# A change to a kernel

A Trainium2 kernel in raw Bass. Each change is traced through the code before it is run; then its result is given, and at the end why.

## The inputs

From the reference program:

~~~python
D_MODEL = 1024
BATCH = 1
SEQ = 256
DEPTH = 2
CHUNK = 64
EPS = 1e-6
GM_WIDTH = 1024
GM_GROUPS = 4
GM_BLOCK = 128
MLA_HEADS = 8
MLA_NOPE = 128
MLA_ROPE = 64
MLA_VDIM = 128
MLA_QK_DIM = MLA_NOPE + MLA_ROPE
MLA_Q_RANK = 384
MLA_KV_RANK = 256
MLA_WIDTH = MLA_HEADS * MLA_VDIM
ROPE_THETA = 10000.0
Q_BLOCK = 128
LRU_WIDTH = 1280
LRU_BLOCKS = 16
LRU_BW = LRU_WIDTH // LRU_BLOCKS
LRU_C = 8.0
CONV_W = 4
IN_SIZES = (GM_WIDTH, GM_WIDTH, GM_WIDTH, MLA_Q_RANK, MLA_KV_RANK, MLA_ROPE, MLA_WIDTH,
            LRU_WIDTH, LRU_WIDTH, D_MODEL, D_MODEL, D_MODEL)
N_IN = sum(IN_SIZES)
N_A = DEPTH // 2
N_B = DEPTH - N_A
POOL_WINDOWS = (2, 4, 8, 16)
POOL_GROUP = D_MODEL // len(POOL_WINDOWS)
N_HEADS = 16
HEAD_DIM = 64
N_KV_GROUPS = 4
HEADS_PER_GROUP = N_HEADS // N_KV_GROUPS
CMP_STRIDE = 16
CMP_LEN = 2 * CMP_STRIDE
CMP_HIDDEN = 128
SLC_BLOCK = 64
N_SELECT = 16
WINDOW = 512
Q_BLOCK_2 = 64
N_BRANCH = 3
ROPE_THETA_2 = 500000.0
ROT_DIM = HEAD_DIM // 4
D_FF = 2816
def setup_inputs(seed=0):
    out = dict(first_inputs(seed))
    for name, value in second_inputs(seed + 1).items():
        if name != "x":
            out[name + "_2"] = value
    return out
def setup_inputs(seed=0):
    import zlib
    import numpy as np
    out = dict(_drawn_inputs(seed))
    spreads = {}
    factors = {'gm_ln_g': 4.464,
     'gm_ln_b': 4.127,
     'gm_bs': 3.979,
     'mla_q_norm_g': 8.0,
     'mla_kv_norm_g': 8.0,
     'lru_b_a': 42.332,
     'lru_b_x': 24.612,
     'norm_kv_2': 8.0,
     'cmp_pos_k_2': 8.0,
     'cmp_pos_v_2': 4.129,
     'ffn_conv_b_2': 4.882,
     'norm_ple_2': 8.0}
    for name, (base, spread) in spreads.items():
        noise = np.random.default_rng([zlib.crc32(name.encode()), seed]).standard_normal(out[name].shape)
        drawn = base * np.exp(spread * noise) if base else spread * noise
        out[name] = __import__('jax').numpy.asarray(drawn.astype(out[name].dtype))
    for name, factor in factors.items():
        out[name] = (out[name] * factor).astype(out[name].dtype)
    return out
~~~

## The kernel

This version passes the check below. Parts that the changes do not touch are left out, as marked.

~~~python
import math
from collections import defaultdict
from contextlib import ExitStack
import numpy as np
import concourse.bass as bass
from concourse import mybir
F32 = mybir.dt.float32
F32R = mybir.dt.float32r
I32 = mybir.dt.int32
ACT = mybir.ActivationFunctionType
ALU = mybir.AluOpType
AX = mybir.AxisListType
P = 128
D = 1024
TOK = 256
TT = TOK // P
KT = D // P
# ... lines 18 to 20 left out
GM_GROUPS = 4
QR, KVR, ROPE, NOPE, VD, HEADS = 384, 256, 64, 128, 128, 8
QKD = NOPE + ROPE
LRU = 1280
LT = LRU // P
# ... lines 26 to 42 left out
FT = FF // P
# ... lines 44 to 131 left out
LAYER_ROWS = (("pre", KT), ("post", KT), ("qn", 3), ("kvn", 2), ("cw", CONV1 * LT), ("cb", LT),
              ("ba", LT), ("bx", LT), ("lam", LT))
# ... lines 134 to 152 left out
    def given(self, key, k=1):
        self.n[key] += k
        return k
    def taken(self, key, k=1):
        self.n[key] += k
        return self.n[key]
    def bank(self, ring, j=0):
        return (self.n[ring] + j) % 4 + (0 if ring == "J" else 4)
    def turn(self, ring, j=0):
        return (self.n[ring] + j) // 4 + 1
    def go(self, key, k):
        self.n[key] += k
def program(nc, slots, ins, out):
    ctx = ExitStack()
    with ctx:
# ... lines 168 to 177 left out
        def kb(n):
            return (None, [P, 256 * n], F32)
# ... lines 180 to 185 left out
        w_hi = [sb(f"w_hi{b}", [P, PIECE], F32R) for b in range(RING)]
        landing = overlay([(f"raw{b}", [P, PIECE], F32) for b in range(RING)])
        raw = [landing[f"raw{b}"] for b in range(RING)]
        w_lo = [sb(f"w_lo{b}", [P, PIECE], F32R) for b in range(RING)]
        rs = sb("rs", [P, TOK])
        cell = sb("cell", [P, 1])
        sink = sb("sink", [P, 1])
        hf = sb("hf", [P, 2, TOK])
        decay = sb("decay", [P, L, LT])
        dt1 = sb("dt1", [P, 4, L, LT])
        sm = sb("sm", [P, 4, 16])
        ln = sb("ln", [P, 8])
        o = overlay(
            [("R", [P, LT, TOK], F32), ("I", [P, LT, TOK], F32),
             ("cqv", [P, 5, TOK], F32), ("c_hi", [P, 5, TOK], F32R), ("c_lo", [P, 5, TOK], F32R),
             ("wg", [P, 2, 2, len(PAIRS), P], F32), ("kr", [P, TOK], F32), kb(1),
             ("q", [P, HEADS, TOK], F32), ("qr", [P, 4, TOK], F32), ("kn", [P, HEADS, TOK], F32),
             ("vm", [P, TT, HEADS * VD], F32), ("krz", [P, 2, TOK], F32), ("xc", [P, LT, TOK], F32),
             ("zc", [P, LT, TOK], F32)],
            [kb(20), ("S1", [P, HEADS, TOK], F32), ("S0", [P, HEADS, P], F32), ("p0T", [P, HEADS, P], F32),
# ... lines 206 to 215 stand in the diff
             ("hu", [P, KT, TOK], F32)],
            [(None, [P, 9, TOK], F32), ("p_hi", [P, L * 2, TOK], F32R), ("p_lo", [P, L * 2, TOK], F32R), kb(3),
             (None, [P, KT, TOK], F32),
             ("y2_hi", [P, FT, TOK], F32R), ("y2_lo", [P, FT, TOK], F32R), ("ua", [P, 2, TOK], F32),
             ("ug", [P, 2, TOK], F32), ("sg", [P, 2, TOK], F32)],
            [("p_in", [P, L, TT, 256], F32), ("pf", [P, L * 2, TOK], F32)],
            [("cos2", [P, TOK], F32), ("sin2", [P, TOK], F32), ("vsw", [P, TT, 2, 256], F32), ("gt", [P, TT, 48], F32),
             ("nm", [P, 2, 16], F32), ("sums", [P, 2, 16], F32), ("rg", [P, 2, 16], F32), ("cm", [P, 32], F32),
             ("pb", [P, 2], F32), ("kcz", [P, 2, NG, 16], F32)],
            [kb(17), ("ident_r", [P, P], F32R), ("causal_r", [P, P], F32R), ("rtmp", [P, 2, TOK], F32),
             ("om", [P, 2, TT, 256], F32), ("otmp", [P, 2, 256], F32), ("Tc", [P, TT, NH, 16], F32)],
            [kb(28), ("q2", [P, KT, TOK], F32), ("kr2", [P, 4, TOK], F32), ("kz", [P, 2, 4, 2, TOK], F32),
             ("h2_hi", [P, KT, TOK], F32R), ("h2_lo", [P, KT, TOK], F32R), ("gtT", [P, TOK], F32), ("tcT", [P, NG, TOK], F32),
             kb(1), ("w1", [P, 2, 16, P], F32), ("cc", [P, 2, 4, TOK], F32), ("w2", [P, 2, P], F32), ("ge", [P, 4, 60], F32),
             ("kcd", [P, 64], F32), ("posi", [P, TOK], I32), ("ang", [P, 4, TOK], F32), ("vcz", [P, NG, 256], F32)],
            [kb(56), ("t1T", [P, 4, 4, P], F32), ("t0T", [P, 4, 2, P], F32)],
            [kb(78), ("T1", [P, 2, 4, 2, TOK], F32), ("T0", [P, 2, 4, 2, P], F32)],
            [kb(102), (None, [P, 816], F32), ("TcP", [P, TT, NH, 32], F32)],
        )
        ps = [ctx.enter_context(nc.psum_tensor(f"bank{b}", [P, 512], F32)) for b in range(8)]
        sems = {n: ctx.enter_context(nc.semaphore(n)) for n in (
            [f"raw_full{b}" for b in range(RING)] + ["hi_done", "w_split", "w_begun"]
            + [f"full{b}" for b in range(8)] + [f"free{b}" for b in range(8)]
            + ["const_in", "x_in", "rows_zero", "rows_in", "par_ready", "x_ready", "sq", "mean_sq", "rstd", "hf_ready",
               "h_hi_done", "h_ready", "act_part", "dve_step", "act_step", "conv_ready", "cq_raw", "cq_f", "c_hi_done",
               "c_ready", "ms_c", "rstd_c", "kr_raw", "kr_ready", "qr_raw", "q_ready", "kv_ready", "gate_zero",
               "gate_in", "gate_used", "attn_dead", "s_ready", "p_exp", "p_ready", "pT_ready", "zb_ready", "y_f",
               "y_hi_done", "y_ready", "yc_f", "yc_hi_done", "yc_ready", "ln_sq", "ln_rstd", "m_hi_done", "v_ready", "ln_in", "ws_in", "wsT_ready", "vn_ready", "u_dead", "ln_part",
# ... lines 244 to 248 left out
        full, free = ([sems[f"{k}{b}"] for b in range(8)] for k in ("full", "free"))
        c = {k: cst[:, a:b] for k, (a, b) in CONST.items()}
        R, I, cqv, c_hi, c_lo, wg = o["R"], o["I"], o["cqv"], o["c_hi"], o["c_lo"], o["wg"]
        q, qr, kn, vm, kr, krz, xc, zc = o["q"], o["qr"], o["kn"], o["vm"], o["kr"], o["krz"], o["xc"], o["zc"]
        S1, S0, p0T, p1T, zb, yb_hi, yb_lo = (o[k] for k in ("S1", "S0", "p0T", "p1T", "zb", "yb_hi", "yb_lo"))
        vT, lng, lnb, uz, yc_hi, yc_lo = (o[k] for k in ("vT", "lng", "lnb", "uz", "yc_hi", "yc_lo"))
        rec = o["rec"]
        G, ya_hi, ya_lo, ws, wsT, bs = (o[k] for k in ("G", "ya_hi", "ya_lo", "ws", "wsT", "bs"))
# ... lines 257 to 276 left out
        def _(sp):
# ... lines 278 to 302 left out
            for l in range(L):
# ... lines 304 to 316 left out
                def square(label, t, c0):
                    for i in range(2):
                        for j in range(2):
                            load(j, rows_of(t, l, 0, KT, i * 2 * SW + (c0 + j * SW), SW))
                        w.go("S", 2)
                square("zb", w_in, COL_ZB)
                square("v", w_in, COL_V)
# ... lines 324 to 327 left out
                square("ga", w_in, COL_GA)
                square("a", ins["w_proj_a"], 0)
                square("gb", w_in, COL_GB)
                square("b", ins["w_proj_b"], 0)
                square("gc", w_in, COL_GC)
# ... lines 333 to 336 left out
                square("out", ins["w_out"], 0)
# ... lines 338 to 379 left out
        def _(pool):
# ... lines 381 to 415 left out
            for l in range(L):
# ... lines 417 to 429 left out
                pool.dma_start(ws[:, :, :], ins["gm_ws"][bass.ds(l, 1)].rearrange("a g i j -> i (a g) j"))\
                    .then_inc(sems["ws_in"], 16)
                pool.dma_start(bs[:, :, :].rearrange("p g j -> p (g j)"),
# ... lines 433 to 449 left out
        def _(pe):
# ... lines 451 to 465 left out
            def features(j, job, cols, act, k0=0, start=True, stop=True, ready=None, tiles=KT,
                         only=(0, 1), last_use=True, width=P):
                slot = w.n["S"] + j
                k_tiles, n = SLOTS[slot]
                hi, lo = act
                banks = [w.bank("J", job + t) for t in range(len(cols))]
                if start:
                    for t, bank in enumerate(banks):
                        pe.wait_ge(free[bank], w.turn("J", job + t))
                parts = [(half, k, ka) for half, (ka, kb) in enumerate(halves(k_tiles)) if half in only
                         for k in range(ka, kb)]
                for half, k, ka in parts:
                    if k == ka:
                        b = half_ready(slot, half)
                    if ready:
                        pe.wait_ge(sems[ready], w.value(ready, k0 + k + 1 - tiles))
                    for t, col in enumerate(cols):
                        mm = three(ps[banks[t]][0:width, 0:TOK], col(w_hi[b], k - ka, n), col(w_lo[b], k - ka, n),
                                   hi[:, k0 + k, :], lo[:, k0 + k, :],
                                   start and k == parts[0][1], stop and k == parts[-1][1],
                                   last_use and k == ka and t == 0)
                        if k == parts[-1][1] and stop:
                            mm.then_inc(sems[f"full{banks[t]}"], 1)
            def queries(j, job):
                slot = w.n["S"] + j
                for half, n in ((0, 2), (1, 1)):
# ... lines 492 to 495 left out
                    for k in range(3):
                        for t, bank in enumerate(banks):
                            at = (k * n + t) * P
                            mm = three(acc(bank), w_hi[b][:, at:at + P], w_lo[b][:, at:at + P],
                                       c_hi[:, k, :], c_lo[:, k, :], k == 0, k == 2, k == 0 and t == 0)
                            if k == 2:
                                mm.then_inc(sems[f"full{bank}"], 1)
            def tokens(j, job, act):
# ... lines 504 to 508 left out
                for half, (ka, kb) in enumerate(halves(k_tiles)):
                    b = half_ready(slot, half)
                    for k in range(ka, kb):
# ... lines 512 to 537 left out
            def keys_values(j, job, act):
                slot = w.n["S"] + j
                bs_ = [half_ready(slot, half) for half in range(2)]
                hi, lo = ([t[b][:, :].rearrange("p (h n) -> p h n", h=4) for b in bs_] for t in (w_hi, w_lo))
                for t in range(4):
                    bank = w.bank("J", job + t)
                    pe.wait_ge(free[bank], w.turn("J", job + t))
                    for k in range(2):
                        mm = three(acc(bank), hi[k][:, t, 0:NOPE], lo[k][:, t, 0:NOPE],
                                   act[0][:, k, :], act[1][:, k, :], k == 0, k == 1)
                    mm.then_inc(sems[f"full{bank}"], 1)
                for t in range(TT):
                    bank = w.bank("J", job + 4 + t)
                    pe.wait_ge(free[bank], w.turn("J", job + 4 + t))
                    for k in range(2):
                        mm = three(ps[bank][:, :], act[0][:, k, t * P:(t + 1) * P], act[1][:, k, t * P:(t + 1) * P],
                                   hi[k][:, :, NOPE:2 * P], lo[k][:, :, NOPE:2 * P], k == 0, k == 1, t == TT - 1)
                    mm.then_inc(sems[f"full{bank}"], 1)
            h = (h_hi, h_lo)
            TWO = [plain(0), plain(P)]
# ... lines 558 to 564 left out
            for l in range(L):
                norm_sum(G, KT, 2)
                w.go("h_ready", KT)
                for i in range(5):
                    features(0, 0, TWO, h, ready="h_ready")
                    features(1, 2, TWO, h)
                    w.go("S", 2), w.go("J", 4)
                features(0, 0, TWO, h)
                features(1, 2, [plain(0)], h)
                features(2, 3, TWO, h)
                features(3, 5, [plain(0, 64)], h, width=64)
                for job, t0, n in ((6, 0, 3), (7, 3, 2)):
                    b = w.bank("J", job)
                    pe.wait_ge(free[b], w.turn("J", job))
                    pe.wait_ge(sems["cq_raw"], w.taken("cq_raw", n))
                    for t in range(n):
                        mm = pe.matmul(acc(b), c["ones"], m[:, t0 + t, :], start=(t == 0), stop=(t == n - 1))
                    mm.then_inc(sems[f"full{b}"], 1)
                pe.wait_ge(sems["conv_ready"], w.taken("conv_ready", LT))
                pe.wait_ge(sems["gate_in"], w.taken("gate_in", 16 * 2 * len(gate_pieces())))
                for t in range(LT):
                    rep, o_ = t // 5, t % 5
                    near = [(n, i_) for n, (oo, i_) in enumerate(PAIRS) if oo == o_]
                    for g in range(2):
                        b = side()
                        for n, (pair, i_) in enumerate(near):
                            mm = pe.matmul(acc(b), wg[:, g, rep, pair, :], xc[:, 5 * rep + i_, :],
                                           start=(n == 0), stop=(n == len(near) - 1))
                        filled(mm, b)
                b = side()
                pe.wait_ge(free[w.bank("J", 5)], w.turn("J", 5) + 1)
                filled(pe.matmul(acc(b), c["swap1"], kr[:, :], start=True, stop=True), b)
                w.go("S", 4), w.go("J", 8)
# ... lines 598 to 611 stand in the diff
                    pe.wait_ge(free[w.bank("J", -j)], w.turn("J", -j) + 1)
                for j in range(4):
                    b = side()
                    for n in range(2):
                        hd = 2 * j + n
                        pe.matmul(ps[b][:, n * TOK:(n + 1) * TOK], q[:, hd, P:TOK], kn[:, hd, :], start=True, stop=False)
                        mm = pe.matmul(ps[b][:, n * TOK:(n + 1) * TOK], qr[:, j, P:TOK],
                                       krz[:, n, :], start=False, stop=True)
                    filled(mm, b)
                for j in range(2):
                    b = side()
                    for n in range(4):
                        hd = 4 * j + n
                        pe.matmul(ps[b][:, n * P:(n + 1) * P], q[:, hd, 0:P], kn[:, hd, 0:P], start=True, stop=False)
                        mm = pe.matmul(ps[b][:, n * P:(n + 1) * P], qr[:, hd // 2, 0:P],
                                       krz[:, hd % 2, 0:P], start=False, stop=True)
                    filled(mm, b)
                def square(label, act, ready=None):
                    for i in range(2):
                        for j in range(2):
                            features(j, 2 * j, TWO, act, ready=None if j else ready)
                        w.go("S", 2), w.go("J", 4)
                square("zb", h)
# ... lines 635 to 649 left out
                                           start=(k == 0), stop=(k == TT - 1))
                        filled(mm, b)
                turn_pair(0)
                turn_pair(1)
                pe.wait_ge(free[w.bank("K", -3)], w.turn("K", -3) + 1)
                pe.wait_ge(free[w.bank("K", -4)], w.turn("K", -4) + 1)
                pv(0, 2)
                turn_pair(2)
                pv(1, 4)
                turn_pair(3)
                pv(2, 4)
                pv(3, 3)
                pe.drain().then_inc(sems["attn_dead"], w.given("attn_dead"))
                for i in range(2):
                    for j in range(2):
                        tokens(j, 2 * j, h)
                    w.go("S", 2), w.go("J", 4)
                pe.wait_ge(sems["ws_in"], w.taken("ws_in", 32))
                transposes([ws[:, g, :] for g in range(GM_GROUPS)])
                for i in range(4):
# ... lines 670 to 675 stand in the diff
                    b = side()
                    for n in range(TT):
# ... lines 678 to 684 stand in the diff
                square("b", (yb_hi, yb_lo))
                pe.drain().then_inc(sems["b_used"], w.given("b_used"))
                square("gc", h)
                w.go("yc_ready", LT)
                for i in range(2):
                    for j in range(2):
                        ready = None if j else "yc_ready"
                        features(2 * j, 2 * j, TWO, (yc_hi, yc_lo), stop=False, ready=ready, tiles=LT)
                        features(2 * j + 1, 2 * j, TWO, (yc_hi, yc_lo), k0=5, start=False, ready=ready, tiles=LT)
                    w.go("S", 4), w.go("J", 4)
                w.go("m_ready", KT)
                square("out", h, "m_ready")
                norm_sum(G, KT, KT)
            w.go("f_ready", 2)
            norm_sum(G, KT, 2)
            pe.wait_ge(sems["p_in_done"], 16)
            for l in range(L):
                transposes([p_in[:, l, t, f * P:(f + 1) * P] for f in range(2) for t in range(TT)])
            pe.wait_ge(sems["u_ready"], w.taken("u_ready", KT))
            def pooled(g):
# ... lines 705 to 717 left out
            def ffn(l):
                norm_sum(G, KT, 4 if l else 2)
                w.go("h_ready", KT)
                for i in range(FT // 2):
                    features(0, 0, TWO, h, ready="h_ready")
                    features(1, 2, TWO, h)
                    w.go("S", 2), w.go("J", 4)
                w.go("f_ready", FT)
                for i in range(2):
                    for j in range(2):
                        for k, n in enumerate((8, 8, 6)):
                            features(3 * j + k, 2 * j, TWO, (y2_hi, y2_lo), k0=8 * k, start=k == 0, stop=k == 2,
                                     ready=None if j else "f_ready", tiles=FT)
# ... lines 731 to 733 left out
                for n in range(2):
                    features(0, 4 * n, [plain((4 * n + t) * P) for t in range(4)],
# ... lines 736 to 738 left out
                square("ple", h, "h_ready")
# ... lines 740 to 757 left out
            for j in range(4):
                features(j, 2 * j, TWO, h, ready=None if j else "h_ready")
# ... lines 760 to 777 left out
            features(0, 0, [plain(0, 48)], h2, width=48)
# ... lines 779 to 788 left out
            def query(g):
                features(g, 2 * g, TWO, h2)
# ... lines 791 to 923 left out
        def _(act):
            w = Walk(act, "act")
            def hi(j, half, ahead=2):
                slot = w.n["S"] + j + ahead
                if slot < len(SLOTS):
                    piece, b, size = piece_of(slot, half)
                    act.wait_ge(sems[f"raw_full{b}"], landed(piece))
                    act.copy(w_hi[b][:, 0:size], raw[b][:, 0:size]).then_inc(sems["hi_done"], 1)
# ... lines 932 to 942 left out
            def norm(src, squares_ready=False):
# ... lines 944 to 949 left out
                act.activation(rs[:, :], rs[:, :], ACT.Sqrt).then_inc(sems["rstd"], w.given("rstd"))
            def split_h():
                for t in range(KT):
                    act.wait_ge(sems["hf_ready"], w.taken("hf_ready"))
                    act.copy(h_hi[:, t, :], hf[:, t % 2, :]).then_inc(sems["h_hi_done"], w.given("h_hi_done"))
            act.wait_ge(sems["const_in"], 16)
            act.copy(sink[:, :], c["ones"][:, 0:1])
# ... lines 957 to 963 left out
            def root(i, tile0):
                t = dyn(i, 1, tile0)
                act.wait_ge(sems["sqrt_ask"], w.taken("sqrt_ask"))
                act.activation(R[:, t, :], R[:, t, :], ACT.Sqrt).then_inc(sems["sqrt_done"], w.given("sqrt_done"))
            def high_yc(i, tile0):
                t = dyn(i, 1, tile0)
                act.wait_ge(sems["yc_f"], w.taken("yc_f"))
                act.copy(yc_hi[:, t, :], R[:, t, :]).then_inc(sems["yc_hi_done"], w.given("yc_hi_done"))
            for l in range(L):
# ... lines 973 to 975 left out
                for i in range(5):
                    for n in range(2):
                        hi(0, n)
                        first_of("J", n, xc[:, dyn(i, 2, n), :], ACT.Identity,
                                 bias=par[:, bass.ds(l * P + (i * 2 + (ROW["cb"] + n)), 1)],
                                 scale=par[:, bass.ds(l * P + (i * 2 + (ROW["cw"] + 3 * LT + n)), 1)])
                    for n in range(2):
                        hi(1, n)
                        first_of("J", 2 + n, zc[:, dyn(i, 2, n), :], ACT.Sigmoid)
                    w.go("S", 2), w.go("J", 4)
                job = 0
                for j, nt in enumerate((2, 1, 2)):
                    for n in range(2):
                        hi(j, n)
                    for n in range(nt):
                        b = w.bank("J", job)
                        act.wait_ge(full[b], w.turn("J", job))
                        act.activation(m[:, job, :], acc(b), ACT.Square).then_inc(sems["cq_raw"], w.given("cq_raw"))
                        evac("J", job, cqv[:, job, :])
                        job += 1
                hi(3, 0)
                hi(3, 1)
                b = w.bank("J", 5)
# ... lines 999 to 1010 stand in the diff
                        ins_ = act.activation(dst[:, t, :], acc(b), ACT.Sigmoid, bias=vec(l, name, t))
                        ins_.then_inc(free[w.bank("K", 2 * t + g)], 1)
                    act.wait_ge(free[w.bank("K", 2 * t)], w.turn("K", 2 * t) + 1)
                    act.activation(R[:, t, :], R[:, t, :], ACT.Tanh,
                                          scale=decay[:, bass.ds(l, 1), t])\
                                              .then_inc(sems["tanh_ready"], w.given("tanh_ready"))
                w.go("K", 20 + 1 + 4)
                w.go("S", 4), w.go("J", 8)
                for j in range(4):
                    hi(j, 0)
                    evac("J", 3 * j, q[:, 2 * j, :])
                    evac("J", 3 * j + 1, q[:, 2 * j + 1, :])
                    hi(j, 1)
                    evac("J", 3 * j + 2, qr[:, j, :])
                w.go("S", 4), w.go("J", 12)
                for j in range(2):
                    for n in range(4):
                        evac("J", 6 * j + n, kn[:, 4 * j + n, :])
                    hi(j, 0)
                    hi(j, 1)
# ... lines 1031 to 1053 left out
                def y_tile(k, t, hi_part):
                    act.wait_ge(free[w.bank("K", k)], w.turn("K", k) + 1)
                    act.copy(hi_part[:, t, :], hf[:, t % 2, :]).then_inc(sems["y_hi_done"], w.given("y_hi_done"))
# ... lines 1057 to 1066 left out
                    for j in range(2):
                        hi(j, 0)
                        evac("J", 2 * j, vT[:, 0, bass.ds(i * 512 + j * SW, SW)])
                        hi(j, 1)
                        evac("J", 2 * j + 1, vT[:, 1, bass.ds(i * 512 + j * SW, SW)])
                    w.go("S", 2), w.go("J", 4)
                mf = m[:, :, :].rearrange("p (a b) n -> p a (b n)", a=2)
                act.wait_ge(sems["ln_part"], w.taken("ln_part"))
                for t in range(TT):
                    ins_ = act.activation(mf[:, t, :], vT[:, t, :], ACT.Square, accum_out=ln[:, 4 + t:5 + t])
                ins_.then_inc(sems["ln_sq"], w.given("ln_sq"))
                act.wait_ge(sems["ln_part"], w.taken("ln_part"))
                act.activation(ln[:, 6:8], ln[:, 6:8], ACT.Sqrt).then_inc(sems["ln_rstd"], w.given("ln_rstd"))
                w.go("K", 1)
                for i in range(4):
                    for n in range(2):
                        hi(0, n)
                        evac("J", n, uz[:, dyn(i, 2, n), :])
                    root(i, 0)
                    for n in range(2):
                        hi(1, n)
# ... lines 1088 to 1099 stand in the diff
                                evac("J", 2 * j + n, G[:, dyn(i, 4, 2 * j + n), :], ACT.Sigmoid)
                            if j == 0 and tile0 is not None:
                                root(i, tile0)
                        if tile0 is not None:
                            high_yc(i, tile0)
                        w.go("S", 2), w.go("J", 4)
                def idle(label, tile0=None):
                    for i in range(2):
                        for j in range(2):
                            for n in range(2):
                                hi(j, n)
                            if j == 0 and tile0 is not None:
                                root(i, tile0)
                        if tile0 is not None:
                            high_yc(i, tile0)
                        w.go("S", 2), w.go("J", 4)
                def evacuated_all():
                    for j in range(1, 5):
                        act.wait_ge(free[w.bank("J", -j)], w.turn("J", -j) + 1)
                gate("ga", 4)
                idle("a", 6)
# ... lines 1121 to 1125 left out
                for i in range(2):
                    for j in range(2):
# ... lines 1128 to 1131 left out
                        for n in range(2):
                            act.wait_ge(sems["m_f"], w.taken("m_f"))
                            t = dyn(i, 4, 2 * j + n)
                            act.copy(h_hi[:, t, :], m[:, t, :]).then_inc(sems["m_hi_done"], w.given("m_hi_done"))
# ... lines 1136 to 1153 left out
            for t in range(KT):
                act.wait_ge(sems["u_f"], w.taken("u_f"))
                act.copy(h_hi[:, t, :], hu[:, t, :]).then_inc(sems["u_hi_done"], w.given("u_hi_done"))
            for l in range(L):
                act.wait_ge(sems["pf_ready"], w.taken("pf_ready"))
                for f in range(2):
                    ins_ = act.copy(p_hi[:, 2 * l + f, :], pf[:, 2 * l + f, :])
# ... lines 1161 to 1170 left out
            def ffn(l):
# ... lines 1172 to 1174 left out
                for i in range(FT // 2):
# ... lines 1176 to 1187 left out
                    for n in range(2):
                        act.wait_ge(sems["f_f"], w.taken("f_f"))
                        act.copy(y2_hi[:, dyn(i, 2, n), :], ua[:, n:n + 1, :])\
# ... lines 1191 to 1223 left out
            act.copy(ident_r[:, :], c["ident"])
            act.copy(causal_r[:, :], c["causal1"][:, P:TOK]).then_inc(sems["masks_r"], 1)
            def split_h2(tiles):
                for t in tiles:
                    act.wait_ge(sems["hf_ready"], w.taken("hf_ready"))
                    act.copy(h2_hi[:, t, :], hf[:, t % 2, :]).then_inc(sems["h_hi_done"], w.given("h_hi_done"))
# ... lines 1230 to 1290 left out
            def high_o(g):
                b = w.bank("K", at(f"C{g}"))
                act.wait_ge(full[b], w.turn("K", at(f"C{g}")))
                act.copy(h_hi[:, 2 * g:2 * g + 2, :].rearrange("p a n -> p (a n)"), ps[b][:, :])\
# ... lines 1295 to 1330 left out
        def _(dve):
# ... lines 1332 to 1351 left out
                recip_mean(rs[:, :], acc(b), n, "K").then_inc(sems["mean_sq"], w.given("mean_sq"))
# ... lines 1353 to 1357 left out
            def h_tiles(src, gain, low=None, ready="h_ready", high=None, tiles=range(KT)):
                low, high = low or h_lo, high or h_hi
                def full(t):
                    dve.scalar_tensor_tensor(hf[:, t % 2, :], src[:, t, :], gain(t), rs[:, :],
# ... lines 1362 to 1364 left out
                for t in tiles:
                    if t + 1 in tiles:
                        if t > tiles[0]:
                            dve.wait_ge(sems[ready], w.value(ready))
                        full(t + 1)
                    dve.wait_ge(sems["h_hi_done"], w.taken("h_hi_done"))
                    dve.tensor_tensor(low[:, t, :], hf[:, t % 2, :], high[:, t, :].bitcast(F32),
                                      ALU.subtract).then_inc(sems[ready], w.given(ready))
# ... lines 1373 to 1386 left out
                dve.tensor_copy(par[:, 2 * u * P:2 * u * P + n], ps[b][:, 0:n]).then_inc(free[w.bank("K", 4 + u)], 1)
                dve.wait_ge(free[w.bank("K", 4 + u)], w.turn("K", 4 + u) + 1)
            w.go("K", 8)
            lam = par[:, 0:2 * P].rearrange("p (l n) -> p l n", l=2)[:, :, ROW["lam"]:ROW["lam"] + LT]
# ... lines 1391 to 1423 left out
            def begin(t):
                dve.wait_ge(sems["tanh_ready"], w.taken("tanh_ready"))
                dve.tensor_tensor(xc[:, t, :], xc[:, t, :], I[:, t, :], ALU.mult)
                ins_ = dve.tensor_scalar(rec[:, :, :], R[:, t, :], 1.0, None, ALU.add)
# ... lines 1428 to 1430 left out
                dve.reciprocal(rec[:, :, :], rec[:, :, :]).then_inc(sems["dve_step"], w.given("dve_step"))
                dve.wait_ge(sems["dve_step"], w.value("dve_step"))
            def finish(t):
                dve.wait_ge(sems["sqrt_done"], w.taken("sqrt_done"))
                dve.scalar_tensor_tensor(R[:, t, :], R[:, t, :], 2.0, rec[:, :, :], ALU.mult, ALU.mult)\
# ... lines 1436 to 1438 left out
                dve.tensor_scalar(I[:, t, :], rec[:, :, :], 2.0, -1.0, ALU.mult, ALU.add)\
# ... lines 1440 to 1448 left out
            def last(t):
                dve.wait_ge(sems["yc_hi_done"], w.taken("yc_hi_done"))
                dve.tensor_tensor(yc_lo[:, t, :], R[:, t, :], yc_hi[:, t, :].bitcast(F32), ALU.subtract)\
                    .then_inc(sems["yc_ready"], w.given("yc_ready"))
            for l in range(L):
                norm_h(x, lambda t: vec(l, "pre", t))
                for i in range(5):
                    for n in range(2):
                        lo(0, n)
                    for n in range(2):
# ... lines 1459 to 1461 left out
                        for d in range(1, CONV1):
                            ins_ = dve.scalar_tensor_tensor(
                                xc[:, t, d:TOK], ps[b][:, 0:TOK - d].rearrange("p (a n) -> p a n", a=1),
                                par[:, bass.ds(l * P + (i * 2 + (ROW["cw"] + (3 - d) * LT + n)), 1)],
# ... lines 1466 to 1479 left out
                dve.drain().then_inc(sems["conv_ready"], LT)
                for j in range(4):
                    lo(j, 0), lo(j, 1)
                for k, n in enumerate((QR, KVR)):
                    b = w.bank("J", 6 + k)
                    dve.wait_ge(full[b], w.turn("J", 6 + k))
                    ins_ = recip_mean(hf[:, k, :], acc(b), n, "J", 6 + k)
                ins_.then_inc(sems["ms_c"], w.given("ms_c"))
                dve.wait_ge(sems["rstd_c"], w.taken("rstd_c"))
                for t in range(5):
                    dve.scalar_tensor_tensor(cqv[:, t, :], cqv[:, t, :],
                                                    vec(l, "qn", t) if t < 3 else vec(l, "kvn", t - 3),
                                                    hf[:, t // 3, :], ALU.mult, ALU.mult)\
                                                        .then_inc(sems["cq_f"], w.given("cq_f"))
                for t in range(5):
                    dve.wait_ge(sems["c_hi_done"], w.taken("c_hi_done"))
                    dve.tensor_tensor(c_lo[:, t, :], cqv[:, t, :], c_hi[:, t, :].bitcast(F32), ALU.subtract)\
                        .then_inc(sems["c_ready"], w.given("c_ready"))
                w.go("S", 4), w.go("J", 8)
                w.go("K", 20)
                def rotate(t, k, first=False):
                    if not first:
                        dve.wait_ge(sems["q_ready"], w.value("q_ready"))
                    b = w.bank("K")
                    dve.wait_ge(full[b], w.turn("K"))
                    ins_ = dve.tensor_tensor(hf[:, k % 2, :], acc(b), c["sin1"], ALU.mult)
                    ins_.then_inc(free[w.bank("K")], 1)
                    dve.wait_ge(free[w.bank("K")], w.turn("K") + 1)
                    dve.tensor_tensor(t, t, c["cos1"], ALU.mult).then_inc(sems["dve_step"], w.given("dve_step"))
                    dve.wait_ge(sems["dve_step"], w.value("dve_step"))
                    dve.tensor_tensor(t, t, hf[:, k % 2, :], ALU.add).then_inc(sems["q_ready"], w.given("q_ready"))
                    w.go("K", 1)
                rotate(kr[:, :], 0, first=True)
                dve.wait_ge(sems["q_ready"], w.value("q_ready"))
                dve.memset(krz[0:64, 1, :], 0.0)
                dve.memset(krz[64:P, 0, :], 0.0)
                dve.tensor_copy(krz[0:64, 0, :], kr[0:64, :])
# ... lines 1517 to 1526 stand in the diff
                        dve.tensor_copy(vm[:, t, j * 512:(j + 1) * 512], ps[b][:, :])\
                            .then_inc(free[w.bank("J", 6 * j + 4 + t)], 1)
                    lo(j, 0), lo(j, 1)
                w.go("S", 2), w.go("J", 12)
                for j in range(4):
                    b = w.bank("K", j)
                    dve.wait_ge(full[b], w.turn("K", j))
                    ins_ = dve.scalar_tensor_tensor(S1[:, 2 * j:2 * j + 2, :],
                                                    ps[b][:, :].rearrange("p (a n) -> p a n", a=2), attn_scale,
                                                    c["mask1"].unsqueeze(1).to_broadcast([P, 2, TOK]), ALU.mult, ALU.add)
                    ins_.then_inc(free[w.bank("K", j)], 1)
                for j in range(2):
                    b = w.bank("K", 4 + j)
                    dve.wait_ge(full[b], w.turn("K", 4 + j))
                    ins_ = dve.scalar_tensor_tensor(S0[:, 4 * j:4 * j + 4, :],
                                                    ps[b][:, :].rearrange("p (a n) -> p a n", a=4), attn_scale,
                                                    c["mask0"].unsqueeze(1).to_broadcast([P, 4, P]), ALU.mult, ALU.add)
                    ins_.then_inc(free[w.bank("K", 4 + j)], 1)
                for j in range(6):
                    dve.wait_ge(free[w.bank("K", j)], w.turn("K", j) + 1)
# ... lines 1547 to 1575 left out
                def low_y(t, lo_part, hi_part):
                    dve.wait_ge(sems["y_hi_done"], w.taken("y_hi_done"))
                    dve.tensor_tensor(lo_part[:, t, :], hf[:, t % 2, :], hi_part[:, t, :].bitcast(F32),
                                             ALU.subtract).then_inc(sems["y_ready"], w.given("y_ready"))
                def yb_tile(k, t):
# ... lines 1581 to 1584 left out
                    dve.tensor_tensor(hf[:, t % 2, :], acc(b), zb[:, t, :], ALU.mult)\
# ... lines 1586 to 1588 left out
                for t in range(HEADS):
                    if t + 1 < HEADS:
                        yb_tile(order[t + 1], t + 1)
                    low_y(t, yb_lo, yb_hi)
# ... lines 1593 to 1616 left out
                ins_ = dve.tensor_copy(wsT[:, :, :].rearrange("p g n -> p (g n)"), ps[b][:, :])
                ins_.then_inc(free[w.bank("K")], 1)
                dve.wait_ge(free[w.bank("K")], w.turn("K") + 1)
                dve.memset(wsT[64:P, :, 0:64], 0.0).then_inc(sems["wsT_ready"], w.given("wsT_ready"))
                w.go("K", 1)
                for i in range(4):
# ... lines 1623 to 1634 left out
                    for n in range(2):
                        t = dyn(i, 2, n)
                        dve.wait_ge(free[w.bank("J", 2 + n)], w.turn("J", 2 + n) + 1)
                        dve.tensor_tensor(uz[:, t, :], uz[:, t, :], m[:, t, :], ALU.mult)
                    last(dyn(i, 1, 0))
                    w.go("S", 2), w.go("J", 4)
                dve.wait_ge(sems["ln_in"], w.taken("ln_in", 32))
                for t in range(TT):
                    dve.scalar_tensor_tensor(vT[:, t, :], vT[:, t, :], ln[:, 6 + t:7 + t], lng[:, :],
                                                  ALU.mult, ALU.mult).then_inc(sems["dve_step"], w.given("dve_step"))
                    dve.wait_ge(sems["dve_step"], w.value("dve_step"))
                for t in range(TT):
                    ins_ = dve.tensor_tensor(vT[:, t, :], vT[:, t, :], lnb[:, :], ALU.add)
                ins_.then_inc(sems["vn_ready"], w.given("vn_ready"))
                dve.wait_ge(sems["ws_in"], w.taken("ws_in", 32))
                dve.wait_ge(sems["yc_ready"], w.value("yc_ready"))
                def ya_tile(t):
                    dve.wait_ge(sems["y_ready"], w.value("y_ready"))
                    b = w.bank("K", t)
                    dve.wait_ge(full[b], w.turn("K", t))
                    ins_ = dve.tensor_tensor(hf[:, t % 2, :].rearrange("p (a n) -> p a n", a=2),
                                             acc(b).rearrange("p (a n) -> p a n", a=2),
                                             bs[:, t * GM_GROUPS // KT, :].unsqueeze(1).to_broadcast([P, 2, P]), ALU.add)
                    ins_.then_inc(free[w.bank("K", t)], 1)
# ... lines 1659 to 1672 stand in the diff
                            for n in range(2):
                                lo(j, n)
                            if j == 0 and tile0 is not None:
                                finish(dyn(i, 1, tile0))
                            for n in range(2):
                                evacuate(i, 2 * j + n)
                        if tile0 is not None:
                            last(dyn(i, 1, tile0))
                        w.go("S", 2), w.go("J", 4)
                def three_d(b):
                    return acc(b).rearrange("p (a n) -> p a n", a=1)
                def set_merged(i, k):
                    b = w.bank("J", k)
                    dve.wait_ge(full[b], w.turn("J", k))
                    t = dyn(i, 4, k)
                    dve.tensor_tensor(m[:, t, :], G[:, t, :], three_d(b), ALU.mult).then_inc(free[w.bank("J", k)], 1)
                def add_merged(i, k, j=None):
                    j = k if j is None else j
                    b = w.bank("J", j)
                    dve.wait_ge(full[b], w.turn("J", j))
                    t = dyn(i, 4, k)
                    dve.tensor_tensor(hf[:, k % 2:k % 2 + 1, :], G[:, t, :], three_d(b), ALU.mult)\
                        .then_inc(free[w.bank("J", j)], 1)
                    dve.wait_ge(free[w.bank("J", j)], w.turn("J", j) + 1)
                    return dve.tensor_tensor(m[:, t, :], m[:, t, :], hf[:, k % 2:k % 2 + 1, :], ALU.add)
                none = lambda i, k: None
                with_recurrence("ga", 4, none)
# ... lines 1700 to 1722 left out
                for t in range(KT):
                    dve.wait_ge(sems["x_ready"], w.value("x_ready"))
                    dve.scalar_tensor_tensor(hf[:, t % 2, :], m[:, t, :], vec(l, "post", t), rs[:, :],
                                                  ALU.mult, ALU.mult).then_inc(sems["dve_step"], w.given("dve_step"))
                    dve.wait_ge(sems["dve_step"], w.value("dve_step"))
                    dve.tensor_tensor(x[:, t, :], x[:, t, :], hf[:, t % 2, :], ALU.add)\
# ... lines 1729 to 1768 left out
                dve.tensor_copy(flat(pf[:, 2 * l:2 * l + 2, :]), ps[b][:, :]).then_inc(free[w.bank("K", l)], 1)
# ... lines 1770 to 1785 left out
            def add_x(label, slots):
# ... lines 1787 to 1858 left out
            dve.tensor_copy(pb[:, :], ps[b][:, 0:2]).then_inc(free[w.bank("K", at("bias"))], 1)
# ... lines 1860 to 1992 left out
                    dve.tensor_copy(dst, ps[b][:, :]).then_inc(free[w.bank("K", at(f"X{g}.{n}"))], 1)
# ... lines 1994 to 2085 left out
                dve.tensor_copy(flat(x[:, 2 * k:2 * k + 2, :]), ps[b][:, :]).then_inc(free[w.bank("K", k)], 1)
# ... lines 2087 to 2106 left out
~~~

## The check

Each version is built for the chip and then run in the instruction-level simulator with its race detector on. The run must end, and the outputs must be finite and agree with the reference within bounds. A version can fail by a data race, a semaphore race, a deadlock, NaN or inf, wrong values, a read of memory that it has not written, or a refusal by the build. The simulator fills memory that was never written with NaN and refuses most reads of bytes that still belong to an earlier tile.

## Change 1, to the kernel above

~~~diff
--- before.py
+++ after.py
@@ -206,10 +206,10 @@
              ("p1T", [P, 2, 4, P], F32), ("zb", [P, HEADS, TOK], F32),
              ("yb_hi", [P, KT, TOK], F32R), ("yb_lo", [P, KT, TOK], F32R),
              ("vT", [P, TT, GM], F32), ("lng", [P, GM], F32), ("lnb", [P, GM], F32),
-             ("uz", [P, KT, TOK], F32), ("rec", [P, 1, TOK], F32), kb(4), ("yc_hi", [P, LT, TOK], F32R), ("yc_lo", [P, LT, TOK], F32R)],
+             ("uz", [P, KT, TOK], F32), ("rec", [P, 1, TOK], F32), ("wsT", [P, GM_GROUPS, P], F32),
+             ("bs", [P, GM_GROUPS, P], F32), ("yc_hi", [P, LT, TOK], F32R), ("yc_lo", [P, LT, TOK], F32R)],
             [kb(20), ("G", [P, KT, TOK], F32), ("ya_hi", [P, KT, TOK], F32R), ("ya_lo", [P, KT, TOK], F32R)],
-            [kb(20), ("ws", [P, GM_GROUPS, P], F32), ("wsT", [P, GM_GROUPS, P], F32),
-             ("bs", [P, GM_GROUPS, P], F32)],
+            [kb(20), ("ws", [P, GM_GROUPS, P], F32)],
             [kb(20), ("tok_in", [P, TT, D], F32), ("rows", [P, 7, P], F32)],
             [kb(20), (None, [P, KT, TOK], F32),
              ("hp", [P, KT, 8 + TOK], F32), ("ha", [P, KT, 8 + TOK], F32), ("hb", [P, KT, 8 + TOK], F32),
@@ -598,14 +598,14 @@
                 pe.wait_ge(sems["c_ready"], w.taken("c_ready", 5))
                 for j in range(4):
                     queries(j, 3 * j)
+                w.go("S", 4), w.go("J", 12)
+                ckv = (c_hi[:, 3:5, :], c_lo[:, 3:5, :])
+                keys_values(0, 0, ckv)
                 for j in range(4):
                     b = side()
-                    pe.wait_ge(free[w.bank("J", 3 * j + 2)], w.turn("J", 3 * j + 2) + 1)
+                    pe.wait_ge(free[w.bank("J", 3 * j - 10)], w.turn("J", 3 * j - 10) + 1)
                     filled(pe.matmul(acc(b), c["swap1"], qr[:, j, :], start=True, stop=True), b)
-                w.go("S", 4), w.go("J", 12)
-                ckv = (c_hi[:, 3:5, :], c_lo[:, 3:5, :])
-                for j in range(2):
-                    keys_values(j, 6 * j, ckv)
+                keys_values(1, 6, ckv)
                 w.go("S", 2), w.go("J", 12)
                 pe.wait_ge(sems["q_ready"], w.taken("q_ready", 6))
                 for j in range(1, 5):
@@ -670,6 +670,11 @@
                     features(0, 0, TWO, h)
                     features(1, 2, TWO, h)
                     w.go("S", 2), w.go("J", 4)
+                def half_square(i, act, ready=None):
+                    for j in range(2):
+                        features(j, 2 * j, TWO, act, ready=None if j else ready)
+                    w.go("S", 2), w.go("J", 4)
+                half_square(0, h)
                 pe.wait_ge(sems["wsT_ready"], w.taken("wsT_ready"))
                 pe.wait_ge(sems["vn_ready"], w.taken("vn_ready"))
                 for t in range(KT):
@@ -678,7 +683,7 @@
                         mm = pe.matmul(ps[b][:, n * P:(n + 1) * P], vT[:, n, t * P:(t + 1) * P],
                                        wsT[:, t * GM_GROUPS // KT, :], start=True, stop=True)
                     filled(mm, b)
-                square("ga", h)
+                half_square(1, h)
                 w.go("y_ready", 2 * KT)
                 square("a", (ya_hi, ya_lo), "y_ready")
                 square("gb", h)
@@ -999,12 +1004,14 @@
                 act.wait_ge(full[b], w.turn("J", 5))
                 act.activation(kr[0:64, :], ps[b][0:64, 0:TOK], ACT.Identity)
                 evac("J", 5, kr[64:128, :], rows_=64)
-                act.wait_ge(sems["ms_c"], w.taken("ms_c"))
-                act.activation(hf[:, :, :], hf[:, :, :], ACT.Sqrt).then_inc(sems["rstd_c"], w.given("rstd_c"))
-                for t in range(5):
-                    act.wait_ge(sems["cq_f"], w.taken("cq_f"))
-                    act.copy(c_hi[:, t, :], cqv[:, t, :]).then_inc(sems["c_hi_done"], w.given("c_hi_done"))
                 for t in range(LT):
+                    if t == 2:
+                        act.wait_ge(sems["ms_c"], w.taken("ms_c"))
+                        act.activation(hf[:, :, :], hf[:, :, :], ACT.Sqrt).then_inc(sems["rstd_c"], w.given("rstd_c"))
+                    if t == 4:
+                        for k in range(5):
+                            act.wait_ge(sems["cq_f"], w.taken("cq_f"))
+                            act.copy(c_hi[:, k, :], cqv[:, k, :]).then_inc(sems["c_hi_done"], w.given("c_hi_done"))
                     for g, (dst, name) in enumerate(((R, "ba"), (I, "bx"))):
                         b = w.bank("K", 2 * t + g)
                         act.wait_ge(full[b], w.turn("K", 2 * t + g))
@@ -1088,12 +1095,15 @@
                         first_of("J", 2 + n, m[:, dyn(i, 2, n), :], ACT.Sigmoid)
                     high_yc(i, 0)
                     w.go("S", 2), w.go("J", 4)
-                for t in range(KT):
-                    act.wait_ge(sems["y_f"], w.taken("y_f"))
-                    act.copy(ya_hi[:, t, :], hf[:, t % 2, :]).then_inc(sems["y_hi_done"], w.given("y_hi_done"))
-                w.go("K", 8)
+                def high_ya():
+                    for t in range(KT):
+                        act.wait_ge(sems["y_f"], w.taken("y_f"))
+                        act.copy(ya_hi[:, t, :], hf[:, t % 2, :]).then_inc(sems["y_hi_done"], w.given("y_hi_done"))
+                    w.go("K", 8)
                 def gate(label, tile0):
                     for i in range(2):
+                        if label == "ga" and i == 1:
+                            high_ya()
                         for j in range(2):
                             for n in range(2):
                                 hi(j, n)
@@ -1517,10 +1527,11 @@
                 dve.tensor_copy(krz[64:P, 1, :], kr[64:P, :]).then_inc(sems["q_ready"], w.given("q_ready"))
                 for j in range(4):
                     lo(j, 0), lo(j, 1)
-                for j in range(4):
-                    rotate(qr[:, j, :], j)
                 w.go("S", 4), w.go("J", 12)
                 for j in range(2):
+                    if j == 1:
+                        for k in range(4):
+                            rotate(qr[:, k, :], k)
                     for t in range(TT):
                         b = w.bank("J", 6 * j + 4 + t)
                         dve.wait_ge(full[b], w.turn("J", 6 * j + 4 + t))
@@ -1659,14 +1670,17 @@
                     dve.wait_ge(free[w.bank("K", t)], w.turn("K", t) + 1)
                     dve.tensor_tensor(hf[:, t % 2, :], hf[:, t % 2, :], uz[:, t, :], ALU.mult)\
                         .then_inc(sems["y_f"], w.given("y_f"))
-                ya_tile(0)
-                for t in range(KT):
-                    if t + 1 < KT:
-                        ya_tile(t + 1)
-                    low_y(t, ya_lo, ya_hi)
-                w.go("K", 8)
+                def all_ya():
+                    ya_tile(0)
+                    for t in range(KT):
+                        if t + 1 < KT:
+                            ya_tile(t + 1)
+                        low_y(t, ya_lo, ya_hi)
+                    w.go("K", 8)
                 def with_recurrence(label, tile0, evacuate):
                     for i in range(2):
+                        if label == "ga" and i == 1:
+                            all_ya()
                         if tile0 is not None:
                             begin(dyn(i, 1, tile0))
                         for j in range(2):
~~~

### Trace

1. Inventory, in diff order.
 - Overlay: `wsT` and `bs` leave the `ws` column and replace `kb(4)` after `rec`.
 - PE attention: `w.go("S", 4), w.go("J", 12)` moves up, `keys_values(0, 0, ckv)` runs before the four `swap1` matmuls on `qr`, and the index becomes `3 * j - 10`.
 - PE: `half_square(0, h)` precedes the eight `vT`/`wsT` jobs and `half_square(1, h)` follows them.
 - ACT: the `ms_c` Sqrt moves to gate trip t=2 and the `c_hi` copies to t=4.
 - ACT: the `ya_hi` copies become `high_ya()`, called at `ga`, i=1.
 - DVE: the `qr` rotations move between the two `vm` evacuations.
 - DVE: the ya work becomes `all_ya()`, called at `ga`, i=1.

2. Overlay bytes. `kb(4)` is 4 KiB per partition; `wsT` is 4·128·4 = 2 KiB and `bs` is 2 KiB, so nothing after them shifts. Column two in KiB: S1 20-28, S0 28-32, p0T 32-36, p1T 36-40, zb 40-48, yb_hi 48-56, yb_lo 56-64, vT 64-72, lng 72-76, lnb 76-80, uz 80-88, rec 88-89, wsT 89-91, bs 91-93, yc_hi 93-103. In column one, 80-wide blocks over 128-wide tiles give 2+3+3+3+2 = 13 PAIRS, so wg is 26 KiB at 35-61. Then kr 61-62, a gap of 1, q 63-71, qr 71-75, kn 75-83, vm 83-91, krz 91-93, xc 93-103. The new neighbours in column one are the tail of `vm` for `wsT`, and `krz` for `bs`. Space does not grow.

3. Is `vm` dead when `wsT` is written? DVE's `tensor_copy(wsT...)` reads the bank filled by `transposes([ws...])`, which PE issues after `pv(3, 3)` and `pe.drain()`. The Trainium skill's TensorE page states that matmuls start and complete in program order, so every read of `vm` precedes that fill. In the next layer, `vm` is rewritten only after a `full` from PE matmuls behind the old `wsT` reads. Closed.

4. Is `krz` dead when the `bs` DMA lands? The scores read `krz`, and `attn_dead` follows them on PE. The wait ahead of the pool DMAs is left out. The unchanged `ws` occupies 20-22, inside S1, and the DMA into `ws` is issued just before the one into `bs`, so the wait that guards `ws` stands ahead of `bs` too. S1 is read up to the probability transposes, after the scores, so a wait covering S1 also covers `krz`. DVE reads `bs` only after `dve.wait_ge(sems["ws_in"], w.taken("ws_in", 32))`, which stays ahead of `all_ya`.

5. The `qr` wait. The old job `3j+2` at base n becomes `3j+2-12 = 3j-10` at base n+12: -10, -7, -4, -1. Bank and turn use `(n+j) % 4` and `(n+j) // 4`, giving the same bank and value. `keys_values(0, 0)` jobs 0..3 already waited for jobs -4..-1 to be emptied, so these waits are met at once. ACT's writes of `qr` are therefore ordered before the swaps.

6. Can the attention order deadlock? PE runs kv(0), four swaps, kv(1). The swaps are K jobs 21..24; 21..23 need gate banks 17..19, freed by ACT, and 24 needs job 20, freed by `rotate(kr[:, :], 0, first=True)`. No swap needs a `qr` rotation. kv(1) jobs 6..9 need jobs 2..5: 2 and 3 are `kn`, emptied by ACT; 4 and 5 are `vm` for j=0, which DVE empties before rotating. DVE's `lo(0, ...)` now stands before the rotations, but neither the swaps nor kv(1) needs them. K order stays gates, kr, four qr, scores on all three engines.

7. Rotation dependencies. `q_ready` rises once for kr, once for krz and four times for qr: six, as PE takes. Each later `rotate` waits on the current value before reusing `hf`. The intervening `vm` copies touch 83-91, not `qr` or `hf`. Closed.

8. ACT gates. At t=0 and t=1 ACT empties K0..K3; at t=2 it waits `ms_c`. DVE gives `ms_c` after `full` of J jobs 6 and 7, which PE fills before any gate and whose inputs are the five earlier Square activations. PE may stall on K banks meanwhile, but DVE does not need the gates. At t=4 ACT waits five `cq_f`, given by DVE after `rstd_c` from t=2. DVE then needs only `c_hi_done`. PE waits `c_ready` after the gates, so no cycle. Memory: gates write R 0-10 and I 10-20; the moved work touches `hf`, cqv 20-25 and c_hi 25-30.

9. Does writing R before `ms_c` lose an order on the previous layer's reads? ACT reaches the gates after `hf_ready` waits of the new norm, which DVE gives after its earlier `last` reads of R. PE's gate results also follow `conv_ready`, from a DVE drain. Closed.

10. Early G. ACT at `ga`, i=0 writes G tiles 0..3, 20-24, before the ya work. Old `wsT` sat at 22-24, and old `bs` at 24-26 was in the half written at i=1; both have left. Only `ws` 20-22 remains, and its transposes precede the feature matmuls whose `full` ACT awaits. No live reader remains there.

11. Weight ring against the new PE order. DVE at `ga`, i=0 calls `lo` for two slots, each running ahead, before `all_ya`, while PE does two slots and then eight K jobs that need DVE from the fifth on. Could `lo(1, 1)` need a slot PE starts only after those jobs? RING and the release lines are left out. The earlier version has the same dependency one step before: PE did the last u iteration's two slots and then waited `vn_ready`, which DVE gives only after finishing that iteration. All these slots have two halves. The DVE u-loop's `lo` lines are left out, yet its `w.go("S", 2)` covers two slots, and ACT's visible `hi(0, n)` and `hi(1, n)` there have the same look-ahead. The new stall sits at the same distance, so the shown lines give no cycle.

12. Recurrence in `ga`, i=0. DVE `begin(4)`, `finish(4)` waits `sqrt_done`; ACT's `root(0, 4)` follows two evacuations fed by `half_square(0, h)`. `last` waits `yc_hi_done` from `high_yc(0, 4)`, which waits `yc_f` from `finish`. All are independent of ya. At i=1 ACT enters `high_ya` and DVE `all_ya` together; the y_f/y_hi_done exchange runs 8 trips. `w.go("K", 8)` occurs once on each side.

13. Operand visibility for ya. `uz` is written by DVE before the `last` that gives `yc_ready`, and the wait on `yc_ready` remains before `all_ya`. `rec`, rewritten at i=0, is 88-89 and misses `wsT` at 89. `vn_ready` and `wsT_ready` are given before `with_recurrence`, so PE's waits are met. `square("a", ...)` still waits `y_ready`. Closed.

14. Weighing. No fault follows. The riskiest new access is the `bs` DMA over `krz`, closed by the wait that must already guard `ws` over S1; next is the ring look-ahead, matched by the earlier u-loop stall. Both lean partly on omitted lines. The forecast is a pass.

Verdict before the run: it passes the check (chance of passing: 84 in 100).

### Result

The version passed the check. It also gave the right result on a Trainium2 chip.

## Why change 1 passed

A near version failed with a data race:

~~~text
RaceCondition: Single-core race (core 0)
WRITE(G) without proper synchronization with prior op READ(wsT) which is PE instruction #1849, but this WRITE is only synchronized with PE instructions through #1842.
Prior Instruction I-3288 :  PE Matmult out=[dt.float32@bank4_set+128:[[512, 128], [1, 128]]] in=[dt.float32@wsT_set:[[512, 128], [1, 128]], dt.float32@vT_set+1152:[[2048, 128], [1, 128]]] start_tensor_calc=True stop_tensor_calc=True tile_size=(128, 128) tile_position=(0, 0)  update:S[full4]++1
[cut]
~~~

From that version to this one:

~~~diff
--- before.py
+++ after.py
@@ -207,8 +207,8 @@
              ("yb_hi", [P, KT, TOK], F32R), ("yb_lo", [P, KT, TOK], F32R),
              ("vT", [P, TT, GM], F32), ("lng", [P, GM], F32), ("lnb", [P, GM], F32),
-             ("uz", [P, KT, TOK], F32), ("rec", [P, 1, TOK], F32), kb(4), ("yc_hi", [P, LT, TOK], F32R), ("yc_lo", [P, LT, TOK], F32R)],
+             ("uz", [P, KT, TOK], F32), ("rec", [P, 1, TOK], F32), ("wsT", [P, GM_GROUPS, P], F32),
+             ("bs", [P, GM_GROUPS, P], F32), ("yc_hi", [P, LT, TOK], F32R), ("yc_lo", [P, LT, TOK], F32R)],
             [kb(20), ("G", [P, KT, TOK], F32), ("ya_hi", [P, KT, TOK], F32R), ("ya_lo", [P, KT, TOK], F32R)],
-            [kb(20), ("ws", [P, GM_GROUPS, P], F32), ("wsT", [P, GM_GROUPS, P], F32),
-             ("bs", [P, GM_GROUPS, P], F32)],
+            [kb(20), ("ws", [P, GM_GROUPS, P], F32)],
             [kb(20), ("tok_in", [P, TT, D], F32), ("rows", [P, 7, P], F32)],
             [kb(20), (None, [P, KT, TOK], F32),
~~~

The weakest place is `half_square(0, h)`, which PE now issues ahead of the eight `vT`/`wsT` jobs. ACT evacuates it at `ga`, i=0 into G tiles 0 to 3, at 20 to 24 KiB. Those evacuations wait only for `full` of the feature matmuls; `high_ya()` and its `y_f` waits come at i=1. So G tiles 0 to 3 are not ordered behind the ya matmuls.

The near version kept `wsT` at 22 to 24 KiB in the `ws` column, under G tiles 2 and 3. Its message names WRITE(G) against READ(wsT) by a PE matmul with `vT_set+1152`, which is n=1, t=1 (1024+128), using group 0 of `wsT`. The write is synchronized only through PE #1842, not #1849. Group 0 starts at 22 KiB, so the writer is likely the tile 2 evacuation; the message does not give the tile.

The line that keeps it right is `("wsT", [P, GM_GROUPS, P], F32),` placed after `rec`, at 89 to 91 KiB. `ws` stays at 20 to 22, but its transposes precede the feature matmuls on PE, which complete in program order by the Trainium skill's TensorE page. The deciding rule comes from the message: a write needs an ordering behind prior reads of its bytes.

The trace in hindsight. Step 10 decided it: it put the early G tiles at 20 to 24 and old `wsT` at 22 to 24, the very pair in the near version's message. Step 4 rested on the left-out wait before the pool DMAs, and step 11 on the left-out RING and release lines; step 2 inferred 13 `PAIRS` from block sizes without their definition. The simulator pass settles that no race was found on `bs` over `krz` and that the ring does not deadlock there; the chip run gave the right result. The near version on a chip: not run.

To carry over. When a producer's jobs are hoisted ahead of another group on PE, list every tile sharing bytes with the hoisted jobs' destination, and check that its last reader is ordered before the evacuation, or that it lives elsewhere.
